# A change to a kernel

A Trainium2 kernel in Tile for eight cores. Each change is traced through the code before it is run; then its result is given, and at the end why.

## The inputs

From the reference program:

~~~python
D_MODEL = 1024
BATCH = 1
SEQ = 2048
DEPTH = 1
HEAD_DIM = 64
FOX_HEADS = 8
FOX_WIDTH = FOX_HEADS * HEAD_DIM
DIFF_HEADS = 4
DIFF_V_DIM = 2 * HEAD_DIM
DIFF_WIDTH = DIFF_HEADS * DIFF_V_DIM
DIFF_QK_WIDTH = DIFF_HEADS * 2 * HEAD_DIM
MIX_WIDTH = FOX_WIDTH + DIFF_WIDTH
D_FF = 4 * D_MODEL
Q_BLOCK = 128
RMS_EPS = 1e-6
FORGET_BIAS_INIT = 3.0
LAMBDA_INIT_STD = 0.1
IN_SPLITS = (FOX_WIDTH, FOX_WIDTH, FOX_WIDTH, FOX_HEADS, DIFF_QK_WIDTH, DIFF_QK_WIDTH, DIFF_WIDTH)
IN_COLS = sum(IN_SPLITS)
kernel_name = "hybrid_fox_diffattn_block"
_drawn_inputs = setup_float32
def setup_float32(seed: int = 0) -> dict:
    key = jax.random.key(0)
    ks = jax.random.split(key, 16)
    f32 = jnp.float32
    def gain(k, n):
        return 1.0 + 0.02 * jax.random.normal(k, (DEPTH, n), f32)
    return {
        "x": jax.random.normal(ks[0], (BATCH, SEQ, D_MODEL), f32),
        "g_pre_mix": gain(ks[1], D_MODEL),
        "w_in": jax.random.normal(ks[2], (DEPTH, D_MODEL, IN_COLS), f32) * D_MODEL ** -0.5,
        "b_forget": FORGET_BIAS_INIT + 0.1 * jax.random.normal(ks[3], (DEPTH, FOX_HEADS), f32),
        "lambda_q1": LAMBDA_INIT_STD * jax.random.normal(ks[4], (DEPTH, HEAD_DIM), f32),
        "lambda_k1": LAMBDA_INIT_STD * jax.random.normal(ks[5], (DEPTH, HEAD_DIM), f32),
        "lambda_q2": LAMBDA_INIT_STD * jax.random.normal(ks[6], (DEPTH, HEAD_DIM), f32),
        "lambda_k2": LAMBDA_INIT_STD * jax.random.normal(ks[7], (DEPTH, HEAD_DIM), f32),
        "g_subln": gain(ks[8], DIFF_V_DIM),
        "w_out": jax.random.normal(ks[9], (DEPTH, MIX_WIDTH, D_MODEL), f32) * MIX_WIDTH ** -0.5,
        "g_post_mix": gain(ks[10], D_MODEL),
        "g_pre_mlp": gain(ks[11], D_MODEL),
        "w_up": jax.random.normal(ks[12], (DEPTH, D_MODEL, D_FF), f32) * D_MODEL ** -0.5,
        "w_down": jax.random.normal(ks[13], (DEPTH, D_FF, D_MODEL), f32) * D_FF ** -0.5,
        "g_post_mlp": gain(ks[14], D_MODEL),
    }
def setup_float32(seed=0):
    import zlib
    import numpy as np
    out = dict(_drawn_inputs(seed))
    spreads = {}
    factors = {'b_forget': 23.312,
     'g_subln': 3.849,
     'g_post_mix': 10.567,
     'g_pre_mlp': 37.481,
     'g_post_mlp': 60.904}
    for name, (base, spread) in spreads.items():
        noise = np.random.default_rng([zlib.crc32(name.encode()), seed]).standard_normal(out[name].shape)
        drawn = base * np.exp(spread * noise) if base else spread * noise
        out[name] = __import__('jax').numpy.asarray(drawn.astype(out[name].dtype))
    for name, factor in factors.items():
        out[name] = (out[name] * factor).astype(out[name].dtype)
    return out
def setup_inputs():
    return {k: jnp.asarray(v).astype(jnp.bfloat16) for k, v in setup_float32(0).items()}
~~~

## The kernel

This version passes the check below.

~~~python
from contextlib import ExitStack, nullcontext
import ml_dtypes
import numpy as np
import concourse.bass as bass
from concourse import mybir
from concourse.kernels.custom_comms.operand import DstId, remote_transfer
from concourse.libnrt import (
    PhysicalAddress,
    get_dma_mask_from_physical,
    logical_to_physical_core_id,
)
ACT = mybir.ActivationFunctionType
ALU = mybir.AluOpType
AX = mybir.AxisListType
F32 = mybir.dt.float32
BF = mybir.dt.bfloat16
GROUPS = [list(range(8))]
P = 128
S = 2048
D = 1024
KD = 8
CH = 512
NCH = 4
NT = 16
FF = 4096
NF = 32
EPS = 1e-6
LAM_INIT = 0.2
AUG = 99
NORM_LIMIT = 560.0
EXCHANGE_NS = 2500
def input_shard_spec():
    return {}
def kernel(tc, ins, outs):
    nc = tc.nc
    out = outs[0]
    x = ins["x"]
    w_in, w_out, w_up, w_down = ins["w_in"], ins["w_out"], ins["w_up"], ins["w_down"]
    slopes = 4.0 ** -(np.arange(8) // 2 + 1.0)
    pos = np.arange(S)
    t_identb = nc.inline_tensor(np.eye(P).astype(ml_dtypes.bfloat16), name="c_identb")
    keep = np.where(np.arange(P)[None, :] >= np.arange(P)[:, None], 3.0e38, 0.0)
    t_pair = nc.inline_tensor(np.tile(np.eye(64), (2, 2)).astype(np.float32), name="c_pair")
    t_mask = nc.inline_tensor(keep.astype(ml_dtypes.bfloat16), name="c_mask")
    aug = np.zeros((2, 9, 35, S))
    aug[0, :, 32:] = -1.0
    aug[1, :, 0:3] = 1.0
    for row, v in ((0, pos // P * P), (1, pos % P)):
        aug[0, 0:8, row] = aug[1, 0:8, 32 + row] = -8.0 * np.outer(slopes, v)
    t_aug = nc.inline_tensor(aug.astype(ml_dtypes.bfloat16), name="c_aug")
    t_qcol = nc.inline_tensor((-8.0 * slopes[:, None, None] * (np.arange(P)[None, :, None] + P * np.arange(NT)[None, None, :]))
                              .astype(np.float32), name="c_qcol")
    t_tri = nc.inline_tensor(np.triu(np.full((P, P), 8.0)).astype(np.float32), name="c_tri")
    with ExitStack() as st:
        pp = st.enter_context(tc.sbuf_pool(name="pp", bufs=1))
        dr = st.enter_context(tc.tile_pool(name="dr", bufs=1, space=bass.MemoryType.DRAM))
        psS = st.enter_context(tc.psum_pool(name="psS", bufs=3))
        ps1 = st.enter_context(tc.psum_pool(name="ps1", bufs=1))
        def bank(tag, shape, dt=F32):
            if tag == "sc":
                return psS.tile(shape, dt, name="sc", tag="sc")
            return ps1.tile(shape, dt, name=tag, tag=tag)
        w_upt = pp.tile([P, KD, FF], BF, name="w_upt")
        w_ot = pp.tile([P, KD, D], BF, name="w_ot")
        qkx = ExitStack()
        qkp = qkx.enter_context(tc.sbuf_pool(name="qkp", bufs=1, side="right"))
        qF = qkp.tile([P, S], BF, name="qF")
        kF = qkp.tile([P, S], BF, name="kF")
        qD = qkp.tile([P, S], BF, name="qD")
        kD = qkp.tile([P, S], BF, name="kD")
        V = pp.tile([P, NT, 194], BF, name="V")
        identb = pp.tile([P, P], BF, name="identb")
        mask = pp.tile([P, P], BF, name="mask")
        onesb = pp.tile([P, P], BF, name="onesb")
        rstd = pp.tile([P, NT], F32, name="rstd")
        epst = pp.tile([P, 1], F32, name="epst")
        gpre = pp.tile([P, KD], BF, name="gpre")
        gmlp = pp.tile([P, KD], BF, name="gmlp")
        gsub = pp.tile([P, 1], BF, name="gsub")
        gs8 = pp.tile([P, 1], F32, name="gs8")
        lamv = pp.tile([P, 4, 64], BF, name="lamv")
        neglam = pp.tile([P, 1], F32, name="neglam")
        gpost = pp.tile([P, D], BF, name="gpost")
        gpm = pp.tile([P, D], BF, name="gpm")
        gpm2 = pp.tile([P, 512], BF, name="gpm2")
        pair = pp.tile([P, P], F32, name="pair")
        sendA = pp.tile([P, 8, 192], BF, name="send")
        recvA = pp.tile([P, 8, 192], BF, name="recv")
        wk = st.enter_context(tc.sbuf_pool(name="wk", bufs=1, reuse_waits="tile"))
        ppool = st.enter_context(tc.sbuf_pool(name="ppool", bufs=4, reuse_waits="tile"))
        sm = st.enter_context(tc.sbuf_pool(name="sm", bufs=3, reuse_waits="tile"))
        early = ExitStack()
        ep = early.enter_context(tc.sbuf_pool(name="ep", bufs=1))
        rp = early.enter_context(tc.sbuf_pool(name="rp", bufs=2))
        wqk = ep.tile([P, KD, 2, 2, 64], BF, name="wqk")
        wv = ep.tile([P, KD, 193], BF, name="wv")
        tri = ep.tile([P, P], F32, name="tri")
        eights = ep.tile([P, P], F32, name="eights")
        cz = ep.tile([P, NT, AUG], BF, name="cz")
        sel = ep.tile([P, 2], BF, name="sel")
        bft = ep.tile([P, 1], BF, name="bft")
        fl = ep.tile([P, NT], F32, name="fl")
        c8 = ep.tile([P, NT], F32, name="c8")
        qcol = ep.tile([P, NT], F32, name="qcol")
        nrm = ep.tile([P, NT, 4], F32, name="nrm")
        one16 = ep.tile([P, NT], F32, name="one16")
        xT = [ep.tile([P, KD, CH], BF, name=f"xT{j}") for j in range(NCH)]
        def wcol(c0, step, n, pid):
            return w_in[0, :, bass.ds(pid * step + c0, n)].rearrange("(c p) n -> p c n", p=P)
        def load_xt(j):
            nc.sync.dma_start_transpose(out=xT[j][:], in_=x[0, j * CH:(j + 1) * CH, :])
        nc.gpsimd.memset(onesb[:], 1.0)
        load_xt(0)
        nc.scalar.dma_start(out=gpre[:], in_=ins["g_pre_mix"][0].rearrange("(c p) -> p c", p=P))
        nc.scalar.preload_act_table_set("natural_log_exp_and_others")
        pid_a = nc.scalar.partition_id()
        for s in range(2):
            for side, c0 in ((0, 0), (1, 1544)):
                cols = w_in[0, :, c0:c0 + 1024].rearrange("(c p) (s n) -> s p c n", p=P, s=2)
                nc.scalar.dma_start(out=wqk[:, :, s, side, :], in_=cols[s, :, :, bass.ds(pid_a * 64, 64)])
        load_xt(1)
        load_xt(2)
        load_xt(3)
        pid_s = nc.sync.partition_id()
        pid_g = nc.gpsimd.partition_id()
        nc.gpsimd.memset(epst[:], EPS)
        nc.gpsimd.memset(V[:, :, 0:1], 1.0)
        nc.gpsimd.memset(V[:, :, 193:194], 1.0)
        nc.gpsimd.memset(sel[:], 0.0)
        nc.gpsimd.memset(sel[0:64, 0:1], 1.0)
        nc.gpsimd.memset(sel[64:128, 1:2], 1.0)
        nc.gpsimd.memset(eights[:], 8.0)
        nc.gpsimd.memset(one16[:], 1.0)
        nc.gpsimd.memset(cz[:], 0.0)
        nc.gpsimd.dma_start(out=wv[:, :, 128:192], in_=wcol(1024, 64, 64, pid_g))
        nc.gpsimd.dma_start(out=wv[:, :, 192:193], in_=wcol(1536, 1, 1, pid_g))
        nc.gpsimd.dma_start(out=wv[:, :, 0:128],
                            in_=w_in[0, :, bass.ds((pid_g // 2) * 128 + 2568, 128)].rearrange("(c p) n -> p c n", p=P))
        nc.gpsimd.dma_start(out=tri[:], in_=t_tri[:, :])
        nc.gpsimd.dma_start(out=identb[:], in_=t_identb[:, :])
        nc.gpsimd.dma_start(out=mask[:], in_=t_mask[:, :])
        nc.gpsimd.dma_start(out=bft[:], in_=ins["b_forget"][:, bass.ds(pid_g, 1)].to_broadcast([P, 1]))
        nc.gpsimd.dma_start(out=qcol[:], in_=t_qcol[bass.ds(pid_g, 1), :, :].rearrange("o p t -> (o p) t"))
        for side, tf, td in ((0, qF, qD), (1, kF, kD)):
            nc.sync.dma_start(out=tf[64:AUG, :], in_=t_aug[side, 8, :, :])
            nc.sync.dma_start(out=td[64:AUG, :], in_=t_aug[side, bass.ds(pid_s, 1), :, :].rearrange("o p t -> (o p) t"))
        nc.sync.dma_start(out=gsub[:], in_=ins["g_subln"][0].rearrange("(p o) -> p o", o=1))
        nc.sync.dma_start(out=gmlp[:], in_=ins["g_pre_mlp"][0].rearrange("(c p) -> p c", p=P))
        for i, nme in enumerate(("lambda_q1", "lambda_k1", "lambda_q2", "lambda_k2")):
            nc.sync.dma_start(out=lamv[:, i, :], in_=ins[nme][0:1, :].to_broadcast([P, 64]))
        nc.sync.dma_start(out=gpost[:], in_=ins["g_post_mix"][0:1, :].to_broadcast([P, D]))
        for n in range(2):
            nc.sync.dma_start(out=gpm2[64 * n:64 * n + 64, :], in_=ins["g_post_mlp"][0:1, n * 512:(n + 1) * 512].to_broadcast([64, 512]))
        nc.sync.dma_start(out=pair[:], in_=t_pair[:, :])
        nc.sync.dma_start(out=gpm[:], in_=ins["g_post_mlp"][0:1, :].to_broadcast([P, D]))
        for c in range(2):
            nc.sync.dma_start(out=w_ot[:, c * 4:(c + 1) * 4, :],
                              in_=w_out[0, c * 512:(c + 1) * 512, :].rearrange("(c p) n -> p c n", p=P))
        def load_up(q):
            nc.sync.dma_start(out=w_upt[:, :, q * 512:(q + 1) * 512],
                              in_=w_up[0, :, q * 512:(q + 1) * 512].rearrange("(c p) n -> p c n", p=P))
        for q in range(5):
            load_up(q)
        warm = bank("a", [P, P])
        for i in range(112):
            nc.tensor.matmul(warm[:], lhsT=onesb[:], rhs=onesb[:], start=True, stop=True, skip_group_check=True)
        def project_fox(j):
            vps = bank(f"y{j % 2}", [P, 4, 65])
            for i in range(4):
                for c in range(KD):
                    mm = nc.tensor.matmul(vps[:, i, :], lhsT=xT[j][:, c, i * P:(i + 1) * P], rhs=wv[:, c, 128:193], start=c == 0, stop=c == KD - 1)
            rb = rstd[:, 4 * j:4 * j + 4].unsqueeze(2)
            with tc.high_priority():
                nc.vector.tensor_tensor(out=fl[:, 4 * j:4 * j + 4].unsqueeze(2), in0=vps[:, :, 64:65], in1=rb, op=ALU.mult)
            nc.vector.tensor_tensor(out=V[:, 4 * j:4 * j + 4, 129:193], in0=vps[:, :, 0:64], in1=rb.to_broadcast([P, 4, 64]), op=ALU.mult)
            return mm
        def project_diff(j):
            vps = bank(("sc", "a", "y0", "y1")[j], [P, 4, P])
            for i in range(4):
                for c in range(KD):
                    nc.tensor.matmul(vps[:, i, :], lhsT=xT[j][:, c, i * P:(i + 1) * P], rhs=wv[:, c, 0:128], start=c == 0, stop=c == KD - 1)
            if j < 2:
                for i in range(4):
                    t = 4 * j + i
                    nc.scalar.activation(out=V[:, t, 1:129], in_=vps[:, i, :], func=ACT.Copy, scale=rstd[:, t:t + 1])
            else:
                rb = rstd[:, 4 * j:4 * j + 4].unsqueeze(2).to_broadcast([P, 4, P])
                nc.vector.tensor_tensor(out=V[:, 4 * j:4 * j + 4, 1:129], in0=vps[:], in1=rb, op=ALU.mult)
        Rs = {}
        sqs = {}
        def squares(j, on_act=None, on_dve=None):
            sq = wk.tile([P, KD, CH], BF, name="sq", tag="u_sb") if j % 2 else ep.tile([P, KD, CH], BF, name="sq")
            for lo, hi, eng, behind in (((0, 4, nc.scalar, None), (4, 8, nc.vector, None)),
                                        ((0, 3, nc.scalar, on_act), (3, 5, nc.vector, on_dve), (5, 8, nc.gpsimd, None)),
                                        ((0, 4, nc.scalar, on_act), (4, 8, nc.gpsimd, None)))[min(j, 2)]:
                src = xT[j][:, lo:hi, :]
                with tc.issue_after(behind.ins) if behind is not None else nullcontext():
                    if eng is nc.scalar:
                        eng.activation(out=sq[:, lo:hi, :], in_=src, func=ACT.Square)
                    else:
                        op = eng.tensor_mul(sq[:, lo:hi, :], src, src)
            if j == 3:
                tc.hold_ready_signals(GROUPS, op.ins)
            sqs[j] = sq
            return op
        sq2s = {}
        def sum_squares(j, behind=None):
            sq = sqs[j]
            (nc.gpsimd if j == 2 else nc.vector).tensor_add(sq[:, 0:4, :], sq[:, 0:4, :], sq[:, 4:8, :])
            with tc.issue_after(behind.ins) if behind is not None else nullcontext():
                nc.vector.tensor_add(sq[:, 0:2, :], sq[:, 0:2, :], sq[:, 2:4, :])
            sq2s[j] = rp.tile([P, CH], BF, name="sq2")
            nc.vector.tensor_add(sq2s[j][:], sq[:, 0, :], sq[:, 1, :])
        def row_scale(j):
            sq2 = sq2s[j]
            rps = bank("u", [P, CH])
            nc.tensor.matmul(rps[:], lhsT=onesb[:], rhs=sq2[:], start=True, stop=True)
            rlp = bank("b" if j < 2 else "u", [P, 4])
            for t in range(4):
                nc.tensor.matmul(rlp[:, t:t + 1], lhsT=sq2[:, t * P:(t + 1) * P], rhs=onesb[:, 0:1], start=True, stop=True)
            R = wk.tile([P, CH], F32, name="R", tag="A" if j % 2 else "x1", bufs=2)
            nc.scalar.activation(out=R[:], in_=rps[:], func=ACT.Ln, scale=1.0 / D, bias=epst[:])
            nc.scalar.activation(out=R[:], in_=R[:], func=ACT.Exp, scale=-0.5)
            rl = rstd[:, j * 4:(j + 1) * 4]
            nc.scalar.activation(out=rl, in_=rlp[:], func=ACT.Ln, scale=1.0 / D, bias=epst[:])
            Rs[j] = R, nc.scalar.activation(out=rl, in_=rl, func=ACT.Exp, scale=-0.5)
        def project_qk(j):
            pss = []
            for s in range(2):
                ps = bank("sc" if j < 2 else f"y{s}", [P, CH])
                for c in range(KD):
                    nc.tensor.matmul(ps[:], lhsT=wqk[:, c, s, :, :], rhs=xT[j][:, c, :], start=c == 0, stop=c == KD - 1)
                pss.append(ps)
            return pss
        def normalize_qk(j, pss):
            cs = slice(j * CH, (j + 1) * CH)
            R = Rs[j][0]
            qsqs = []
            for s, (tf, td) in enumerate(((qF, qD), (kF, kD))):
                ps = pss[s]
                nc.vector.tensor_mul(tf[0:64, cs], ps[0:64, :], R[0:64, :])
                evict = nc.vector.tensor_mul(td[0:64, cs], ps[64:128, :], R[64:128, :])
                if j < 2:
                    qsq = rp.tile([P, CH], BF, name="qsq")
                    nc.scalar.activation(out=qsq[:], in_=ps[:], func=ACT.Square)
                else:
                    qsq = ep.tile([P, CH], BF, name=f"qsq{j}{s}")
                    eng = nc.vector if j == 3 and s else nc.gpsimd
                    eng.tensor_mul(qsq[0:64, :], tf[0:64, cs], tf[0:64, cs])
                    eng.tensor_mul(qsq[64:128, :], td[0:64, cs], td[0:64, cs])
                qsqs.append(qsq)
            return qsqs, evict
        def norms(j, qsqs):
            rl = rstd[:, j * 4:(j + 1) * 4]
            nps = bank("b" if j < 2 else "u", [P, 4, 4])
            for s, qsq in enumerate(qsqs):
                for t in range(4):
                    nc.tensor.matmul(nps[:, t, 2 * s:2 * s + 2], lhsT=qsq[:, t * P:(t + 1) * P], rhs=sel[:], start=True, stop=True)
            nt = nrm[:, 4 * j:4 * j + 4, :]
            if j < 2:
                rb = rl.unsqueeze(2).to_broadcast([P, 4, 4])
                nc.vector.tensor_tensor(out=nt, in0=nps[:], in1=rb, op=ALU.mult)
                nc.vector.tensor_tensor(out=nt, in0=nt, in1=rb, op=ALU.mult)
            else:
                nc.vector.tensor_copy(nt, nps[:])
        def augment(col, qT, kT, h):
            ts, hs = slice(8 * h, 8 * h + 8), slice(1024 * h, 1024 * h + 1024)
            rem = rp.tile([P, 8], F32, name="rem")
            z = [cz[:, ts, 64 + i] for i in range(3)]
            nc.vector.tensor_copy(z[0], col[:, ts])
            nc.vector.tensor_tensor(out=rem[:], in0=col[:, ts], in1=z[0], op=ALU.subtract)
            nc.vector.tensor_copy(z[1], rem[:])
            nc.vector.tensor_tensor(out=z[2], in0=rem[:], in1=z[1], op=ALU.subtract)
            if kT is not None:
                nc.vector.tensor_copy(cz[:, ts, 96:99], cz[:, ts, 64:67])
            tp = bank("u", [P, 8, P], BF)
            for i in range(8):
                nc.tensor.transpose(tp[0:AUG, i, :], cz[:, h * 8 + i, :], identb[:])
            copied = nc.vector.tensor_copy(qT[64:67, hs], tp[64:67, :, :].rearrange("p a b -> p (a b)"))
            if kT is not None:
                nc.scalar.activation(out=kT[96:99, hs], in_=tp[96:99, :, :].rearrange("p a b -> p (a b)"), func=ACT.Copy)
            return copied
        def forget_bias(h):
            n = 8 * h + 8
            f2 = rp.tile([P, NT], F32, name="f2")
            fb = rp.tile([P, NT], F32, name="fb")
            nc.vector.tensor_scalar(out=fb[:, 0:n], in0=fl[:, 0:n], scalar1=bft[:], scalar2=None, op0=ALU.add)
            nc.scalar.activation(out=f2[:, 0:n], in_=fb[:, 0:n], func=ACT.Abs)
            nc.scalar.activation(out=f2[:, 0:n], in_=f2[:, 0:n], func=ACT.Exp, scale=-1.0)
            ln = nc.scalar.activation(out=f2[:, 0:n], in_=f2[:, 0:n], func=ACT.Ln, bias=1.0)
            nc.vector.scalar_tensor_tensor(out=fb[:, 0:n], in0=fb[:, 0:n], scalar=0.0, in1=f2[:, 0:n], op0=ALU.min, op1=ALU.subtract)
            cps = bank("u", [P, 2, NT])
            nc.tensor.matmul(cps[:, 0, 0:n], lhsT=tri[:], rhs=fb[:, 0:n], start=True, stop=True)
            nc.tensor.matmul(cps[:, 1, 0:n], lhsT=eights[:], rhs=fb[:, 0:n], start=True, stop=True)
            pre = rp.tile([P, NT + 1], F32, name="pre")
            nc.gpsimd.memset(pre[:, 0:1], 0.0)
            nc.vector.tensor_tensor_scan(out=pre[:, 1:n + 1], data0=one16[:, 0:n], data1=cps[:, 1, 0:n], initial=0.0, op0=ALU.mult, op1=ALU.add)
            nc.vector.tensor_tensor(out=c8[:, 8 * h:n], in0=cps[:, 0, 8 * h:n], in1=pre[:, 8 * h:n], op=ALU.add)
            return ln
        def guard_flag(h):
            n = 32 * h + 32
            over = rp.tile([P, NT * 4], BF, name="over")
            nc.vector.tensor_scalar(out=over[:, 0:n], in0=nrm[:].rearrange("p a b -> p (a b)")[:, 0:n], scalar1=NORM_LIMIT, scalar2=None, op0=ALU.is_gt)
            ops = bank("bu"[h], [1, NT * 4])
            nc.tensor.matmul(ops[:, 0:n], lhsT=onesb[:, 0:1], rhs=over[:, 0:n], start=True, stop=True)
            flag = rp.tile([1, 1], mybir.dt.int32, name="flag")
            nc.vector.tensor_reduce(out=flag[:], in_=ops[:, 0:n], axis=AX.X, op=ALU.max)
            return flag
        def guard(flag, h):
            unsafe = nc.values_load(flag[0:1, 0:1], min_val=0, max_val=P)
            with tc.If(unsafe > 0):
                mtp = bank("u", [P, P], BF)
                nc.tensor.transpose(mtp[:], mask[:], identb[:])
                keepT = wk.tile([P, P], F32, name="keepT", tag="C")
                nc.vector.tensor_scalar(out=keepT[:], in0=mtp[:], scalar1=-1.5e38, scalar2=None, op0=ALU.add)
                for qT, kT, base in ((qD, kD, qcol), (qF, kF, c8)):
                    m8 = rp.tile([P, NT], F32, name="m8")
                    for t in range(8 * h, 8 * h + 8):
                        parts = rp.tile([P, 8], F32, name="parts")
                        np_ = 0
                        for c in range(t // 4 + 1):
                            w = min(CH, (t + 1) * P - c * CH)
                            sc = bank("sc", [P, CH])
                            nc.tensor.matmul(sc[:, 0:w], lhsT=qT[0:AUG, t * P:(t + 1) * P], rhs=kT[0:AUG, c * CH:c * CH + w],
                                             start=True, stop=True)
                            full = w - P if c == t // 4 else w
                            if full:
                                nc.vector.tensor_reduce(out=parts[:, np_:np_ + 1], in_=sc[:, 0:full], axis=AX.X, op=ALU.max)
                                np_ += 1
                            if c == t // 4:
                                dm = wk.tile([P, P], F32, name="dm", tag="B")
                                nc.vector.tensor_tensor(out=dm[:], in0=sc[:, full:w], in1=keepT[:], op=ALU.min)
                                nc.vector.tensor_reduce(out=parts[:, np_:np_ + 1], in_=dm[:], axis=AX.X, op=ALU.max)
                                np_ += 1
                        nc.vector.tensor_reduce(out=m8[:, t:t + 1], in_=parts[:, 0:np_], axis=AX.X, op=ALU.max)
                    shifted = rp.tile([P, NT], F32, name="shifted")
                    ts = slice(8 * h, 8 * h + 8)
                    nc.vector.tensor_tensor(out=shifted[:, ts], in0=base[:, ts], in1=m8[:, ts], op=ALU.subtract)
                    augment(shifted, qT, None, h)
        squares(0)
        sum_squares(0)
        row_scale(0)
        for s in range(2):
            for c in (0, 4):
                w = wqk[:, c:c + 4, s, :, :].rearrange("p c d n -> p c (d n)")
                nc.vector.tensor_tensor(out=w, in0=w, in1=gpre[:, c:c + 4].unsqueeze(2).to_broadcast([P, 4, P]), op=ALU.mult)
        q0, evict = normalize_qk(0, project_qk(0))
        norms(0, q0)
        op = squares(1, Rs[0][1], evict)
        sum_squares(1)
        row_scale(1)
        with tc.issue_after(op.ins):
            for lo, hi in ((128, 193), (0, 128)):
                nc.gpsimd.tensor_tensor(out=wv[:, :, lo:hi], in0=wv[:, :, lo:hi],
                                        in1=gpre[:].unsqueeze(2).to_broadcast([P, KD, hi - lo]), op=ALU.mult)
        q1, _ = normalize_qk(1, project_qk(1))
        norms(1, q1)
        project_fox(0)
        mm = project_fox(1)
        with tc.high_priority():
            ln = forget_bias(0)
            copied = augment(c8, qF, kF, 0)
        flag1 = guard_flag(0)
        with tc.issue_after(mm.ins):
            project_diff(0)
            qk2 = project_qk(2)
            project_diff(1)
        squares(2, Rs[1][1])
        sum_squares(2, copied)
        squares(3, ln)
        guard(flag1, 0)
        tc.no_sync_barrier()
        def load_down(q):
            nc.sync.dma_start(out=w_dn[:, q * 4:(q + 1) * 4, :],
                              in_=w_down[0, q * 512:(q + 1) * 512, :].rearrange("(c p) n -> p c n", p=P))
        def scores(j, diff, kb):
            qT, kT = (qD, kD) if diff else (qF, kF)
            q0 = max(0, kb - 4 * j) * P
            sc = bank("sc", [P, CH])
            nc.tensor.matmul(sc[:, q0:], lhsT=kT[0:AUG, kb * P:(kb + 1) * P], rhs=qT[0:AUG, j * CH + q0:(j + 1) * CH],
                             start=True, stop=True)
            pt = ppool.tile([P, CH], BF, name="pt")
            nc.scalar.activation(out=pt[:, q0:], in_=sc[:, q0:], func=ACT.Exp, scale=0.125)
            if kb >= 4 * j:
                nc.vector.tensor_tensor(out=pt[:, q0:q0 + P], in0=pt[:, q0:q0 + P], in1=mask[:], op=ALU.min)
            return pt
        def pv(j, diff, kb, pt, dst, opens):
            for qb in range(max(0, kb - 4 * j), 4):
                vv = V[:, kb, 0:129] if diff else V[:, kb, 129:194]
                nc.tensor.matmul(dst(qb), lhsT=pt[:, qb * P:(qb + 1) * P], rhs=vv, start=kb == 0 and opens(qb),
                                 stop=kb == 4 * j + qb, skip_group_check=True)
        def put(send, b0, n, diff, acc):
            rec = sm.tile([P, n, 1], F32, name=f"rec{n}")
            den, num = (acc[:, :, 0:1], acc[:, :, 1:129]) if diff else (acc[:, :, 64:65], acc[:, :, 0:64])
            w = 128 if diff else 64
            nc.vector.reciprocal(out=rec[:], in_=den)
            nc.vector.tensor_tensor(out=send[:, b0:b0 + n, 64:192] if diff else send[:, b0:b0 + n, 0:64], in0=num,
                                    in1=rec[:].to_broadcast([P, n, w]), op=ALU.mult)
        def attend_both(j, send, beside=None, steps=()):
            b0 = (j % 2) * 4
            acc = [bank(t, [P, 388]) for t in "ab"]
            dif = [a[:, 0:258].rearrange("p (q c) -> p q c", c=129) for a in acc]
            fox = [a[:, 258:388].rearrange("p (q c) -> p q c", c=65) for a in acc]
            for kb in range(4 * j + 4):
                pd = scores(j, True, kb)
                pf = scores(j, False, kb)
                pv(j, True, kb, pd, lambda qb: dif[qb // 2][:, qb % 2, :], lambda qb: qb % 2 == 0)
                pv(j, False, kb, pf, lambda qb: fox[qb // 2][:, qb % 2, :], lambda qb: False)
                if kb in steps:
                    next(beside, None)
            for h in range(2):
                put(send, b0 + 2 * h, 2, True, dif[h])
                put(send, b0 + 2 * h, 2, False, fox[h])
        def peer(arm, r):
            return logical_to_physical_core_id(arm.logical - arm.logical % 8 + r, arm.node_id_4, trn_type="TRN2")
        def all_to_all(recv, send, expected_ns):
            with tc.collective(replica_groups=GROUPS, shared_outs=[recv[:]], sems=1) as cc:
                for arm in tc.SwitchCoreId([mybir.EngineType.Pool], n=512):
                    rank, taken, transfers = arm.logical % 8, 0, {}
                    masks = {d: get_dma_mask_from_physical(arm.pa.phys, peer(arm, d)) for d in range(8)}
                    for d in sorted(masks, key=lambda d: bin(masks[d]).count("1")):
                        mine = [e for e in range(16) if (masks[d] & ~taken) >> e & 1][:2]
                        assert len(mine) == 2
                        engines = sum(1 << e for e in mine)
                        taken |= engines
                        pa = PhysicalAddress.from_phys(peer(arm, d), node_id=arm.node_id_4)
                        transfers[d] = remote_transfer(dst_ids=[DstId(rid=pa.rid, pnc=pa.pnc)], dma_engine_mask=engines,
                                                       remote_sem=cc.sems[0].sem, src=send[:, d, :], dst=recv[:, rank, :])
                    cc.remote_dma_fused([transfers[d] for d in range(8)])
                cc.wait_inc(cc.sems[0], 16, acquire=[recv[:]], expected_ns=expected_ns)
        def rstd_of(ss, n, w):
            r = sm.tile([P, w], F32, name=f"rst{w}")
            nc.scalar.activation(out=r[:], in_=ss, func=ACT.Ln, scale=1.0 / n, bias=epst[:])
            nc.scalar.activation(out=r[:], in_=r[:], func=ACT.Exp, scale=-0.5)
            return r
        def rstd_pair(ss):
            part = sm.tile([P, 1], F32, name="part")
            nc.vector.tensor_scalar(out=part[:], in0=ss[:, 0:1], scalar1=1.0 / D, scalar2=EPS, op0=ALU.mult, op1=ALU.add)
            r = sm.tile([P, 1], F32, name="rst1")
            nc.scalar.activation(out=r[:], in_=ss[:, 1:2], func=ACT.Ln, scale=1.0 / D, bias=part[:])
            nc.scalar.activation(out=r[:], in_=r[:], func=ACT.Exp, scale=-0.5)
            return r
        def load_rows(h):
            xr = wk.tile([P, D], BF, name="xr", tag="xr")
            nc.sync.dma_start(out=xr[:], in_=x[0, bass.ds(pid_s * P + h * 1024, P), :])
            return xr
        def sumsq(halves, w=512):
            ss = sm.tile([P, 2], F32, name="ss")
            for n, ap in enumerate(halves):
                junk = wk.tile([P, w], BF, name="junk", tag="C")
                nc.scalar.activation(out=junk[:], in_=ap, func=ACT.Square, accum_out=ss[:, n:n + 1])
            return rstd_pair(ss)
        def outproj(h, recv, xr, yb, res):
            o = wk.tile([P, 4, 128], F32, name="o", tag="A", bufs=2)
            rv = recv[:].rearrange("p (h n) c -> p h n c", n=2)
            nc.vector.scalar_tensor_tensor(out=o[:], in0=rv[:, :, 1, 64:192], scalar=neglam[:], in1=rv[:, :, 0, 64:192],
                                           op0=ALU.mult, op1=ALU.add)
            osq = wk.tile([P, 4, 128], F32, name="osq", tag="C")
            nc.vector.tensor_mul(osq[:], o[:], o[:])
            ss4 = sm.tile([P, 4], F32, name="ss4")
            nc.vector.tensor_reduce(out=ss4[:], in_=osq[:], axis=AX.X, op=ALU.add)
            r4 = rstd_of(ss4[:], 128, 4)
            mixr = wk.tile([P, D], BF, name="mixr", tag="A", bufs=2)
            nc.gpsimd.tensor_copy(mixr[:, 0:512].rearrange("p (h c) -> p h c", h=8), recv[:, :, 0:64])
            nc.vector.tensor_tensor(out=mixr[:, 512:1024].rearrange("p (h c) -> p h c", h=4), in0=o[:],
                                    in1=r4[:].unsqueeze(2).to_broadcast([P, 4, 128]), op=ALU.mult)
            tps = bank("u", [P, KD, P], BF)
            for c in range(KD):
                nc.tensor.transpose(tps[:, c, :], mixr[:, c * P:(c + 1) * P], identb[:])
            mixT = wk.tile([P, KD, P], BF, name="mixT", tag="B")
            nc.vector.tensor_copy(mixT[:, 0:4, :], tps[:, 0:4, :])
            nc.vector.tensor_scalar(out=mixT[:, 4:8, :], in0=tps[:, 4:8, :], scalar1=gs8[:], scalar2=None, op0=ALU.mult)
            mps = [bank(yb[n], [P, 512]) for n in range(2)]
            for n in range(2):
                for c in range(KD):
                    if c % 2 == 0:
                        yield
                    nc.tensor.matmul(mps[n][:], lhsT=mixT[:, c, :], rhs=w_ot[:, c, n * 512:(n + 1) * 512],
                                     start=c == 0, stop=c == KD - 1)
            yield
            r1 = sumsq([m[:] for m in mps])
            x1 = wk.tile([P, D], BF, name="x1", bufs=2)
            for n in range(2):
                yield
                hs = slice(n * 512, (n + 1) * 512)
                nc.vector.scalar_tensor_tensor(out=x1[:, hs], in0=mps[n][:], scalar=r1[:], in1=gpost[:, hs], op0=ALU.mult, op1=ALU.mult)
            nc.vector.tensor_add(x1[:], x1[:], xr[:])
            yield
            r2 = sumsq([x1[:, 0:512], x1[:, 512:1024]])
            yield
            x1b = wk.tile([P, D], BF, name="x1b", tag="A", bufs=2)
            nc.vector.tensor_scalar(out=x1b[:], in0=x1[:], scalar1=r2[:], scalar2=None, op0=ALU.mult)
            tps2 = bank("u", [P, KD, P], BF)
            for c in range(KD):
                nc.tensor.transpose(tps2[:, c, :], x1b[:, c * P:(c + 1) * P], identb[:])
            yield
            hT = wk.tile([P, KD, P], BF, name="hT", tag="B")
            nc.vector.tensor_tensor(out=hT[:], in0=tps2[:], in1=gmlp[:].unsqueeze(2).to_broadcast([P, KD, P]), op=ALU.mult)
            res.extend((x1, hT))
        def up(hT, tags, on_dve):
            u = wk.tile([P, NF, P], BF, name="u_sb")
            for g in range(NF // 4):
                ups = bank(tags[g % len(tags)], [P, 4, P])
                for fi in range(4):
                    f = g * 4 + fi
                    for c in range(KD):
                        nc.tensor.matmul(ups[:, fi, :], lhsT=w_upt[:, c, f * P:(f + 1) * P], rhs=hT[:, c, :],
                                         start=c == 0, stop=c == KD - 1)
                rl = wk.tile([P, 4, P], BF, name="rl", bufs=2)
                if on_dve:
                    nc.vector.tensor_scalar(out=rl[:], in0=ups[:], scalar1=0.0, scalar2=None, op0=ALU.max)
                else:
                    nc.scalar.activation(out=rl[:], in_=ups[:], func=ACT.Relu)
                nc.vector.tensor_mul(u[:, g * 4:(g + 1) * 4, :], rl[:], rl[:])
            return u
        def down(u, yb):
            yps = [bank(yb[n], [P, 512]) for n in range(2)]
            for n in range(2):
                for f in range(NF):
                    nc.tensor.matmul(yps[n][:], lhsT=u[:, f, :], rhs=w_dn[:, f, n * 512:(n + 1) * 512],
                                     start=f == 0, stop=f == NF - 1)
            return yps
        def final(yps, x1):
            yo = wk.tile([P, 2, 512], BF, name="yo", tag="A", bufs=2)
            yg = wk.tile([P, 2, 512], BF, name="yg", tag="A", bufs=2)
            ss = sm.tile([P, 2], F32, name="ss")
            for n in range(2):
                hs = slice(n * 512, (n + 1) * 512)
                junk = wk.tile([P, 512], BF, name="junk", tag="C")
                nc.scalar.activation(out=junk[:], in_=yps[n][:], func=ACT.Square, accum_out=ss[:, n:n + 1])
                nc.vector.tensor_tensor(out=yg[:, n, :], in0=yps[n][:], in1=gpm[:, hs], op=ALU.mult)
            r3 = rstd_pair(ss)
            for n in range(2):
                hs = slice(n * 512, (n + 1) * 512)
                nc.vector.scalar_tensor_tensor(out=yo[:, n, :], in0=yg[:, n, :], scalar=r3[:], in1=x1[:, hs], op0=ALU.mult, op1=ALU.add)
            gather([yo[:, n, :] for n in range(2)], lambda n: nc.sync.dma_start(
                out=out[0, 0:1024, n * 512:(n + 1) * 512].rearrange("(r p) d -> p r d", p=P), in_=ev[:, n, :, :]))
        def gather(pieces, store):
            with tc.collective(replica_groups=GROUPS, shared_outs=[ev[:]], sems=2, alternate_barrier_sems=True) as cc:
                for arm in tc.SwitchCoreId([mybir.EngineType.Pool], n=512):
                    rank, dst = arm.logical % 8, peer(arm, 0)
                    pa = PhysicalAddress.from_phys(dst, node_id=arm.node_id_4)
                    for i, piece in enumerate(pieces):
                        cc.remote_dma(ev[:, i, rank, :], piece, remote_sem=cc.sems[i], pid=pa.pnc, routing_id=pa.rid,
                                      dma_engine_mask=get_dma_mask_from_physical(arm.pa.phys, dst))
                    if rank == 0:
                        inc = sum(bin(get_dma_mask_from_physical(peer(arm, r), dst)).count("1") for r in range(8))
                        for i in range(2):
                            cc.wait_inc(cc.sems[i], inc, acquire=[ev[:, i, :, :]], expected_ns=EXCHANGE_NS)
            for i in range(2):
                store(i)
        def down_by_rows(u, x1):
            xs = wk.tile([P, 2, 512], BF, name="xs", tag="xr")
            for i in range(2):
                for n in range(2):
                    nc.sync.dma_start(out=xs[64 * n:64 * n + 64, i, :], in_=x1[64 * i:64 * i + 64, n * 512:(n + 1) * 512])
            yo = wk.tile([P, 2, 512], BF, name="yo", tag="A", bufs=2)
            yg = wk.tile([P, 2, 512], BF, name="yg", tag="A", bufs=2)
            for i in range(2):
                yp = bank("ab"[i], [P, 512])
                for f in range(NF):
                    for n in range(2):
                        nc.tensor.matmul(yp[64 * n:64 * n + 64, :], lhsT=u[:, f, 64 * i:64 * i + 64], rhs=w_dn[:, f, n * 512:(n + 1) * 512],
                                         start=f == 0, stop=f == NF - 1, skip_group_check=True)
                ss = sm.tile([P, 1], F32, name="ssr")
                junk = wk.tile([P, 512], BF, name="junk", tag="C")
                nc.scalar.activation(out=junk[:], in_=yp[:], func=ACT.Square, accum_out=ss[:])
                nc.vector.tensor_tensor(out=yg[:, i, :], in0=yp[:], in1=gpm2[:], op=ALU.mult)
                tot = bank("u", [P, 1])
                nc.tensor.matmul(tot[:], lhsT=pair[:], rhs=ss[:], start=True, stop=True)
                r3 = rstd_of(tot[:], D, 1)
                nc.vector.scalar_tensor_tensor(out=yo[:, i, :], in0=yg[:, i, :], scalar=r3[:], in1=xs[:, i, :], op0=ALU.mult, op1=ALU.add)
            def store(i):
                rows = out[0, 1024:2048, :].rearrange("(r h p) (n d) -> h n p r d", h=2, p=64, n=2)
                for n in range(2):
                    (nc.sync, nc.scalar)[n].dma_start(out=rows[i, n], in_=ev[64 * n:64 * n + 64, i, :, :])
            gather([yo[:, i, :] for i in range(2)], store)
        row_scale(2)
        attend_both(0, sendA)
        q2, _ = normalize_qk(2, qk2)
        sum_squares(3)
        row_scale(3)
        project_fox(2)
        project_fox(3)
        with tc.high_priority():
            forget_bias(1)
            augment(c8, qF, kF, 1)
        attend_both(1, sendA)
        q3, _ = normalize_qk(3, project_qk(3))
        norms(2, q2)
        norms(3, q3)
        flag2 = guard_flag(1)
        project_diff(2)
        project_diff(3)
        nc.vector.tensor_scalar(out=gs8[:], in0=gsub[:], scalar1=1.0 - LAM_INIT, scalar2=None, op0=ALU.mult)
        lpr = wk.tile([P, 2, 64], F32, name="lpr", tag="C")
        lsum = sm.tile([P, 2], F32, name="lsum")
        nc.vector.tensor_mul(lpr[:, 0, :], lamv[:, 0, :], lamv[:, 1, :])
        nc.vector.tensor_mul(lpr[:, 1, :], lamv[:, 2, :], lamv[:, 3, :])
        nc.vector.tensor_reduce(out=lsum[:], in_=lpr[:], axis=AX.X, op=ALU.add)
        nc.scalar.activation(out=lsum[:], in_=lsum[:], func=ACT.Exp)
        nc.vector.tensor_scalar(out=neglam[:], in0=lsum[:, 1:2], scalar1=lsum[:, 0:1], scalar2=-LAM_INIT, op0=ALU.subtract, op1=ALU.add)
        xrA = load_rows(0)
        all_to_all(recvA, sendA, 5000)
        guard(flag2, 1)
        tc.no_sync_barrier()
        early.close()
        lp = st.enter_context(tc.sbuf_pool(name="lp", bufs=1, reuse_waits="tile"))
        w_dn = lp.tile([P, NF, D], BF, name="w_dn")
        nc.gpsimd.tensor_copy(w_upt[:, 0, 2560::512], recvA[:, 0, 0:3])
        nc.gpsimd.tensor_copy(w_dn[:, ::4, 0:1], recvA[:, :, 0:1])
        for q in range(5, 8):
            load_up(q)
        for q in range(NF // 4):
            load_down(q)
        sendB = pp.tile([P, 8, 192], BF, name="send")
        rowsA, rowsB = [], []
        stepsA = outproj(0, recvA, xrA, ("y0", "y1"), rowsA)
        next(stepsA)
        attend_both(2, sendB, stepsA, range(2, 10))
        recvB = pp.tile([P, 8, 192], BF, name="recv")
        attend_both(3, sendB, stepsA, range(1, 12))
        xrB = load_rows(1)
        x1A, hTA = rowsA
        qkx.close()
        evp = st.enter_context(tc.sbuf_pool(name="evp", bufs=1, side="right", reuse_waits="tile"))
        ev = evp.tile([P, 2, 8, 512], BF, name="ev")
        all_to_all(recvB, sendB, EXCHANGE_NS)
        uA = up(hTA, ("u", "y0", "y1"), True)
        for _ in outproj(1, recvB, xrB, ("a", "b"), rowsB):
            pass
        x1B, hTB = rowsB
        yA = down(uA, ("y0", "y1"))
        for r in range(8):
            for n in range(2):
                nc.gpsimd.memset(ev[:, n, r, :], 0.0)
        final(yA, x1A)
        uB = up(hTB, ("u", "sc", "sc"), False)
        down_by_rows(uB, x1B)
~~~

## The check

Each version is built for the chip and then run in the instruction-level simulator with its race detector on. The run must end, and the outputs must be finite and agree with the reference within bounds. A version can fail by a data race, a semaphore race, a deadlock, NaN or inf, wrong values, a read of memory that it has not written, or a refusal by the build. The simulator fills memory that was never written with NaN and refuses most reads of bytes that still belong to an earlier tile. Tile gives a tile its slot at its first write; tiles of one tag take their slots in the order in which the code first writes them, while other ready work may be reordered; a deadlock over slots is found when the kernel is built. The race detector takes semaphore waits and drains, with what follows from them, as order. Queue order serves between TensorE's matmuls and transposes, except in the row-tile case below; on another engine it does not order a compute instruction's write after an earlier compute instruction's read, whatever the distance. It also counts as data races, when nothing orders them, two engines on one PSUM bank and 32-partition quadrant, reads included; two matmuls from different row tiles of one tiling mode into one bank and quadrant; and two Pool instructions in which different Q7 cores both read or both write the same 16 partitions, the cores being counted from each operand's start partition. A wait on an engine's compute instruction covers its earlier compute instructions. Most reads of SBUF or PSUM bytes last written under another tensor's name are refused, padding included.

## Change 1, to the kernel above

~~~diff
--- before.py
+++ after.py
@@ -175,7 +175,7 @@
             nc.vector.tensor_tensor(out=V[:, 4 * j:4 * j + 4, 129:193], in0=vps[:, :, 0:64], in1=rb.to_broadcast([P, 4, 64]), op=ALU.mult)
             return mm
         def project_diff(j):
-            vps = bank(("sc", "a", "y0", "y1")[j], [P, 4, P])
+            vps = bank(("sc", "a", "sc", "y1")[j], [P, 4, P])
             for i in range(4):
                 for c in range(KD):
                     nc.tensor.matmul(vps[:, i, :], lhsT=xT[j][:, c, i * P:(i + 1) * P], rhs=wv[:, c, 0:128], start=c == 0, stop=c == KD - 1)
@@ -183,9 +183,10 @@
                 for i in range(4):
                     t = 4 * j + i
                     nc.scalar.activation(out=V[:, t, 1:129], in_=vps[:, i, :], func=ACT.Copy, scale=rstd[:, t:t + 1])
-            else:
-                rb = rstd[:, 4 * j:4 * j + 4].unsqueeze(2).to_broadcast([P, 4, P])
-                nc.vector.tensor_tensor(out=V[:, 4 * j:4 * j + 4, 1:129], in0=vps[:], in1=rb, op=ALU.mult)
+            return vps
+        def scale_diff(j, vps):
+            rb = rstd[:, 4 * j:4 * j + 4].unsqueeze(2).to_broadcast([P, 4, P])
+            nc.vector.tensor_tensor(out=V[:, 4 * j:4 * j + 4, 1:129], in0=vps[:], in1=rb, op=ALU.mult)
         Rs = {}
         sqs = {}
         def squares(j, on_act=None, on_dve=None):
@@ -365,6 +366,7 @@
             project_diff(0)
             qk2 = project_qk(2)
             project_diff(1)
+            diff2 = project_diff(2)
         squares(2, Rs[1][1])
         sum_squares(2, copied)
         squares(3, ln)
@@ -450,6 +452,12 @@
                 junk = wk.tile([P, w], BF, name="junk", tag="C")
                 nc.scalar.activation(out=junk[:], in_=ap, func=ACT.Square, accum_out=ss[:, n:n + 1])
             return rstd_pair(ss)
+        def sumsq_rows(x1):
+            sq = wk.tile([P, D], BF, name="x1sq", tag="C")
+            nc.vector.tensor_mul(sq[:], x1[:], x1[:])
+            ss = sm.tile([P, 1], F32, name="ssx")
+            nc.vector.tensor_reduce(out=ss[:], in_=sq[:], axis=AX.X, op=ALU.add)
+            return rstd_of(ss[:], D, 1)
         def outproj(h, recv, xr, yb, res):
             o = wk.tile([P, 4, 128], F32, name="o", tag="A", bufs=2)
             rv = recv[:].rearrange("p (h n) c -> p h n c", n=2)
@@ -486,7 +494,7 @@
                 nc.vector.scalar_tensor_tensor(out=x1[:, hs], in0=mps[n][:], scalar=r1[:], in1=gpost[:, hs], op0=ALU.mult, op1=ALU.mult)
             nc.vector.tensor_add(x1[:], x1[:], xr[:])
             yield
-            r2 = sumsq([x1[:, 0:512], x1[:, 512:1024]])
+            r2 = sumsq_rows(x1) if h == 0 else sumsq([x1[:, 0:512], x1[:, 512:1024]])
             yield
             x1b = wk.tile([P, D], BF, name="x1b", tag="A", bufs=2)
             nc.vector.tensor_scalar(out=x1b[:], in0=x1[:], scalar1=r2[:], scalar2=None, op0=ALU.mult)
@@ -575,8 +583,11 @@
                 for n in range(2):
                     (nc.sync, nc.scalar)[n].dma_start(out=rows[i, n], in_=ev[64 * n:64 * n + 64, i, :, :])
             gather([yo[:, i, :] for i in range(2)], store)
-        row_scale(2)
-        attend_both(0, sendA)
+        def scale2():
+            row_scale(2)
+            scale_diff(2, diff2)
+            yield
+        attend_both(0, sendA, scale2(), (0,))
         q2, _ = normalize_qk(2, qk2)
         sum_squares(3)
         row_scale(3)
@@ -590,8 +601,7 @@
         norms(2, q2)
         norms(3, q3)
         flag2 = guard_flag(1)
-        project_diff(2)
-        project_diff(3)
+        scale_diff(3, project_diff(3))
         nc.vector.tensor_scalar(out=gs8[:], in0=gsub[:], scalar1=1.0 - LAM_INIT, scalar2=None, op0=ALU.mult)
         lpr = wk.tile([P, 2, 64], F32, name="lpr", tag="C")
         lsum = sm.tile([P, 2], F32, name="lsum")
~~~

### Trace

1. The diff, hunk by hunk.
 - `project_diff`: j=2 moves from bank `y0` to tag `sc` (psS, bufs=3). The scaling for j≥2 leaves, and `vps` is returned.
 - `scale_diff`: new, holds that scaling (DVE, PSUM `vps` times `rstd` into `V[:, 4j:4j+4, 1:129]`).
 - `diff2 = project_diff(2)`: issued behind `mm`, before `squares(2)` and `guard(flag1, 0)`.
 - `sumsq_rows`: new tiles `x1sq` (wk, tag `C`), `ssx` (sm), and `rst1` through `rstd_of`.
 - `outproj`: `r2` takes the new path for h=0 only.
 - `scale2`: generator run in `attend_both(0)` at kb=0; it holds `row_scale(2)` and `scale_diff(2, diff2)`.
 - Late `project_diff(2)` goes; `project_diff(3)` is wrapped in `scale_diff`.

2. Does any caller lose its scaling? For j=0 and 1 the ACT Copy with `scale=rstd[:, t:t + 1]` remains. `return vps` stands at function level, after the `if`. For j=2 `scale2` scales; for j=3 `scale_diff(3, project_diff(3))` does. Every 4-block of V columns 1..128 is written once, with its own `rstd`.

3. Are the operands of the early `project_diff(2)` ready? It reads `xT[2]`, loaded by `load_xt(2)`, and `wv[:, :, 0:128]`, whose gain multiply on Pool, `for lo, hi in ((128, 193), (0, 128))`, is written earlier in the code. `wv` is not written again, so the product equals the late one. Tile draws the waits on both. `rstd[:, 8:12]` is not needed by the matmuls.

4. Does `scale_diff(2)` read an unwritten `rstd`? In `scale2`, `row_scale(2)` comes first; it writes `rl = rstd[:, 8:12]` with Ln and Exp, then DVE reads it. `sq2s[2]` comes from `sum_squares(2, copied)`, before the guard. Python order: `beside` is `scale2()`, `steps=(0,)`; for j=0 kb runs 0..3, and at kb=0 `next(beside, None)` runs up to `yield`. At kb=1..3 nothing is called. All work is thus issued before `normalize_qk(2, qk2)`, which needs `Rs[2][0]`.

5. Can the three `sc` slots deadlock? Code order of first writes: tiles of earlier projections, `project_diff(0)`, `diff2`, the guard's tiles inside the If, then attention. `diff2` stays live over the guard. Guard trips: t=0 to 3 write one `sc` each; t=4 to 7 write two. Each is read by DVE in the same trip and freed without any need of `diff2`. With one slot held, two remain, and slots are taken from a free pool, so no tile has to wait for the slot of `diff2`.

 Attention, j=0, kb=0: pd and pf take the two free slots. Their readers are the Exps, which wait only on their matmuls. Then `row_scale(2)` and `scale_diff` run; the latter frees the third slot. At kb=1 the next `scores` needs the Exp of kb=0, or the release of `diff2`. Neither depends on kb=1. From there all three circulate until kb=3. No cycle is found.

6. Does `row_scale(2)` in the middle block itself? For j=2, `rps` and `rlp` both use `u` with bufs=1: `rlp` waits for the Ln that reads `rps`. That Ln needs `rps` and an `R` slot under tag `x1` (bufs=2). The earlier tile there, R0, was last read in `normalize_qk(0)`, so a slot is available. In `attend_both(0)`, ACT ahead of the Ln holds only Exps for scores already issued. `acc` is in `a` and `b`, untouched by `row_scale(2)`, whose banks are both `u`. `project_diff(1)` in `a` is drained by ACT copies that wait on nothing in attention.

7. PSUM conflicts and bits. `diff2` fills [P, 4, 128] fp32 = 2048 B, one bank. Its four groups run one after another; each ends at c=7 before the next `start`, so a later clear only loses bits of completed groups, not data, as the Trainium skill's PSUM page states for first_mm. DVE reads after all 32 matmuls by a Tile wait. No other live tile is in that bank. `qk2` remains in `y0`, `y1`, and nothing now writes `y0` between it and `project_fox(2)`, which comes after `normalize_qk(2)`.

8. Is V written while it is read? `scale_diff(2)` writes key blocks 8..11. `attend_both(0)` reads blocks 0..3 and `attend_both(1)` 0..7. First readers of 8..11 are in `attend_both(2)`, after the write in code, so Tile orders them.

9. Are the operands legal? `scale_diff` has one PSUM tensor input and one SBUF input on DVE, output bf16 to SBUF. `sumsq_rows`: multiply of SBUF bf16 into SBUF bf16, start partition 0 for both inputs; the reduce goes bf16 to fp32 `ss`, so the accumulation output is not low precision. `rstd_of(ss[:], D, 1)` computes exp(-0.5·ln(ss/1024 + EPS)), the same formula as `rstd_pair`, which splits the sum in two. Squares rounded to bf16 carry about 0.2–0.4 % each, of mixed sign over 1024 terms; the scale barely moves.

10. Tags of the new tiles. `x1sq` is 1024×2 = 2048 B; tag `C` is already 2048 B from `osq` (4×128×4). Order in `outproj(0)`: `osq`, two `junk`, `x1sq`; each earlier one is read or written only by instructions already issued. `rst1` (bufs=3) was used for r2 before as well. `x1` is fully written by both halves and `tensor_add` before the square.

11. Space, since `ssx` is a new tag of three slots at 32 B padding. The late phase:
 - pp: 65536 + 16384 + 6208 + 768 + 64 + 512 + 192 (six small ones) + 4096 + 1024 + 512 + 6144 = 101440.
 - right side: 16384 (qkp, later `ev`).
 - wk: 8192 + 4096 + 4096 + 2048 + 2048 + 2048 + 2048 = 24576.
 - ppool: 4096.
 - sm before: rec2, rst4, rst1, part, ss, ss4, ssr, lsum = 8×96 = 768.
 - w_dn: 65536.

 The total before is 212800; after, 212896. The Trainium skill's SBUF page gives 224 − 16 KiB, about 208 KiB, which is 212992. It fits with 96 B left, a thin margin that depends on the limit being that round figure. The early phase is smaller: xT 32768 + sq 8192 + qsq 4096 + the rest remains below the 65536 of `w_dn`.

12. What waits left with the removed blocks? The ACT squares of x1 and the late PE group had only Tile-made waits. `stepsA` still yields at the same places, so the finish of `rowsA` before `x1A, hTA = rowsA` is unchanged: 14 yields against one plus 8 plus 11 calls. The collectives, their semaphores and `hold_ready_signals` are not touched. `early.close()` frees `xT[2]` after its earlier reads, which remain tracked.

13. Weighing. No fault is established. The riskiest new access is the DVE read of `diff2` across the guard and into attention; it is closed by `row_scale(2)` before `scale_diff(2, diff2)` at kb=0, with two other `sc` slots free meanwhile. The remaining doubts are slot handling around the If and the 96 B of SBUF. The forecast is that the version would pass.

Verdict before the run: it passes the check (chance of passing: 82 in 100).

### Result

The version was refused by the build.

~~~text
ValueError: Not enough space for pool "lp" with 64 kb per partition, max_allocated=0 in MemoryType.SB. There was 63.9375 kb per partition left
Pool allocated at kernel.py:697
~~~

## Trying a fix

The message says pool "lp", opened for `w_dn`, needs 64 kb per partition (32 × 1024 × 2 = 65536 B) and finds 63.9375 kb, 65472 B. It is 64 B short. Recounted while `qkp` is open: pp 101440, qkp 16384, wk 24576, ppool 4096 and sm 864, together 147360. With the 65472 left, the room is 212832, not step 11's 212992; the printed lines do not show what takes the other 160 B. The passing version needed 212800 and had 32 B spare. The new tag in `ss = sm.tile([P, 1], F32, name="ssx")` adds three slots of 32 B, 96 in all. The repair must return at least 64 B. Giving the sum the existing tag `ssr`, with the same shape, dtype and pool, returns all 96 without shrinking any buffer. `x1sq` and `rst1` add nothing to their tags.

~~~diff
--- before.py
+++ after.py
@@ -456,5 +456,5 @@
             sq = wk.tile([P, D], BF, name="x1sq", tag="C")
             nc.vector.tensor_mul(sq[:], x1[:], x1[:])
-            ss = sm.tile([P, 1], F32, name="ssx")
+            ss = sm.tile([P, 1], F32, name="ssr")
             nc.vector.tensor_reduce(out=ss[:], in_=sq[:], axis=AX.X, op=ALU.add)
             return rstd_of(ss[:], D, 1)
~~~

Without the ninth tag, sm returns to 768 B and the total to 212800, as in the version that passed, so `lp` fits with 32 B spare. `ssr` has three slots: the h=0 sum takes one and is read by the Ln long before `down_by_rows` writes two more, so no slot cycle arises. The build stopped before judging `diff2` across the guard; its held `sc` slot leaves two free. That is the main remaining risk. Chance of passing: 86 in 100.

The patched version deadlocked.

~~~text
concourse.bass_interp.DeadlockException: Deadlock detected!
Tile sc_716 (needed by I-709, BassTileConditionalBlock from kernel.py::312) is waiting for a slot of tag 'sc' (without tag= or offset=, a tile's tag is its name) of pool 'psS' (bufs=3); only 1 of that tag's slots is held (by sc_650), but this control-flow block can't start until as many are free as its body uses.
If the tiles on a line above must be live at the same time, raise bufs= for their tag or give some of them another tag.
Core 0, ins I-898, InstTileBarrier from kernel.py::374 deadlocked waiting for instruction I-709, BassTileConditionalBlock from kernel.py::312 to start in instruction I-898
Core 0, ins I-902, InstMatmult from kernel.py::382 deadlocked waiting for instruction I-805, InstTensorCopy from kernel.py::280 to complete in instruction I-902
[cut]
~~~

### A second try, on top of the first

The first fault is gone: the build now places `lp`, and a slot deadlock that it hid shows. Tile sc_716 belongs to the If of `guard`, which can start only when as many `sc` slots are free as its body uses. Its twelve score tiles rotate over all three; sc_650, which by the code is `diff2`, holds one. `scale_diff(2, diff2)` frees it only in `attend_both(0)`, behind `guard(flag1, 0)` and `tc.no_sync_barrier()`, so neither can proceed. Step 5 wrongly let the body run on two slots. The message is cut after I-902. The line that set it off is `diff2 = project_diff(2)`. The guard must need no `sc` slot. Tag `u` serves: `mtp` already requires it, nothing live holds it over either guard, and each score tile is reduced before the next. Other banks hold `qk2` or the accumulators' places.

~~~diff
--- before.py
+++ after.py
@@ -322,5 +322,5 @@
                         for c in range(t // 4 + 1):
                             w = min(CH, (t + 1) * P - c * CH)
-                            sc = bank("sc", [P, CH])
+                            sc = bank("u", [P, CH])
                             nc.tensor.matmul(sc[:, 0:w], lhsT=qT[0:AUG, t * P:(t + 1) * P], rhs=kT[0:AUG, c * CH:c * CH + w],
                                              start=True, stop=True)
~~~

The If then uses only the single `u` slot, which `mtp`, the score tiles and `tp` take in turn, each read by VectorE before the next needs it. `diff2` may stay in its `sc` slot over the first guard, and attention starts on the other two until `scale_diff` frees the third. [P, 512] fp32 fits the bank, and SBUF is unchanged. What remains is a fault first seen in the run, such as slot order around kb=0. Chance of passing: 84 in 100.

The patched version passed the check.

The run confirms that both refusals are gone: `w_dn` fits, and `diff2` can stay live across the first guard. The If body was not shown to run, and nothing was run on a chip. The second try's "twelve score tiles" counts one q/k pair; the body writes 24 over both. Its "must need no `sc` slot" is stricter than the rule: a body that uses at most two would also start beside `diff2`. Its "only the single `u` slot" holds for PSUM; the body still takes SBUF slots in `wk` and `rp`. The patch cures both faults for the check. Inside the guard the score tiles now take turns in one slot. Issuing `project_diff(2)` after the barrier, which was not tried, would also leave the slot free for the guard, but lose its early place.

## Why change 1 failed

The first deciding rule is the allocator's: a new name without `tag=` is a new tag, and each of its `bufs=3` slots is padded to 32 bytes. `sm` is still open when `lp` opens. Before the change its eight tags left just enough room.

The second is Tile's slot rule. An If is scheduled as one unit, and by the deadlock report it starts only when as many slots of a tag are free as its body uses. The rotation that step 5 followed trip by trip does not lower that demand. Before the change `project_diff(2)` came after `attend_both(0)` and `attend_both(1)` and used `y0`, so no `sc` tile stayed live across the first guard. With the guard's scores in `u`, whose one slot `mtp` and `tp` need anyway, the body asks for no `sc` slot.

On a chip. The build refuses this version, so no program exists and nothing reaches a chip.

The trace in hindsight. Step 11 counted the printed tiles rightly, but took "about 208 KiB" as exactly 212992 and accepted a fit of 96 bytes. The printed code could show a nearly full partition and an avoidable tag, since `ssr` had the same shape and pool; it could not show the exact limit.

Step 5 saw that `diff2` stays live over the guard, but counted the slots that each trip needs at one time instead of those that the If demands at its start. That fault showed only once the space was cured. Step 13 rests on the same count where it speaks of two other `sc` slots free meanwhile. It rightly named slot handling around the If and the 96 B as doubts, yet the forecast remained a pass. The patched version keeps `diff2` in `sc` and takes the guard's scores out of it, so the circulation that step 5 drew for attention could stand.

To carry over. When a change adds a tile name to a long-lived multi-buffered pool in a nearly full SBUF, count slots times padded size as new space, and treat a fit of under a few hundred bytes against an approximate limit as no fit shown. Check whether a tag of the same shape already exists. When a tile that an If's body does not use is to stay live across the If, count the slots of its tag that the whole body's new tiles take; they must all be free before the If starts.
